# A change to a kernel

A Trainium2 kernel in raw Bass. Each change is traced through the code before it is run; then its result is given, and at the end why.

## The inputs

From the reference program:

~~~python
D_MODEL = 1024
BATCH = 1
SEQ = 256
DEPTH = 2
DEC_BATCH = 8
DEC_SEQ = 8
PAST_LEN = 1024
PAGE_SIZE = 128
N_EVEN = (DEPTH + 1) // 2
N_ODD = DEPTH // 2
D_A = D_MODEL // 2
DH_A = 64
H_A = D_A // DH_A
R_DECAY = 64
R_ICLR = 64
R_GATE = 128
A_PROJ = 3 * D_A + R_DECAY + R_ICLR + R_GATE
GN_EPS = 64e-5
D_B = D_MODEL // 2
H_B = 4
C_B = D_B // H_B
CHUNK = 128
D_C = D_MODEL // 2
H_C = 8
DH_C = D_C // H_C
CONV_W = 4
LRU_C = 8.0
D_D = D_MODEL // 2
H_D = 8
DH_D = D_D // H_D
DILATED = ((128, 1), (512, 4), (2048, 16))
WINDOW_MAX = 2048
ATT_BLOCK = 128
N_BUCKETS = 32
BUCKET_MAX_DIST = WINDOW_MAX
NEG_BIG = -1e30
N_GROUPS = 4
EXP_PER_GROUP = 4
N_EXPERTS = N_GROUPS * EXP_PER_GROUP
TOP_K_INNER = 2
D_EXPERT = 512
NORM_EPS = 1e-6
kernel_name = 'hybrid_rwkv7_gmlp_rglru_dilated_hmoe_step'
~~~

The reference program's inputs, by name, type and shape:

~~~text
x_prompt: float32 [1, 256, 1024]
x_sample: float32 [8, 8, 1024]
state_wkv: float32 [1, 8, 8, 64, 64]
state_shift: float32 [1, 8, 1792]
state_conv: float32 [1, 8, 3, 512]
state_rglru: float32 [1, 8, 512]
cache_k: float32 [1, 8, 1024, 8, 64]
cache_v: float32 [1, 8, 1024, 8, 64]
norm_mix: float32 [2, 1024]
norm_ffn: float32 [2, 1024]
norm_final: float32 [1024]
w_in_even: float32 [1, 1024, 2816]
w_out_even: float32 [1, 1024, 1024]
shift_mu: float32 [1, 1792]
decay_w0: float32 [1, 512]
decay_up: float32 [1, 64, 512]
iclr_a0: float32 [1, 512]
iclr_up: float32 [1, 64, 512]
gate_up: float32 [1, 128, 512]
key_k: float32 [1, 512]
key_a: float32 [1, 512]
bonus_r_k: float32 [1, 8, 64]
lnx_g: float32 [1, 512]
lnx_b: float32 [1, 512]
sgu_norm_g: float32 [1, 512]
sgu_norm_b: float32 [1, 512]
sgu_w: float32 [1, 4, 128, 128]
sgu_b: float32 [1, 4, 128]
w_in_odd: float32 [1, 1024, 2560]
w_out_odd: float32 [1, 1024, 1024]
conv_w: float32 [1, 4, 512]
conv_b: float32 [1, 512]
rgate_w: float32 [1, 8, 64, 64]
rgate_b: float32 [1, 512]
igate_w: float32 [1, 8, 64, 64]
igate_b: float32 [1, 512]
lru_lambda: float32 [1, 512]
rel_bias: float32 [32, 8]
router_group_w: float32 [2, 1024, 4]
router_group_b: float32 [2, 4]
router_expert_w: float32 [2, 1024, 16]
router_expert_b: float32 [2, 16]
exp_w_gate: float32 [2, 16, 1024, 512]
exp_w_up: float32 [2, 16, 1024, 512]
exp_w_down: float32 [2, 16, 512, 1024]
~~~

## The kernel

This version passes the check below. Parts that the changes do not touch are left out, as marked.

~~~python
from collections import namedtuple
from contextlib import ExitStack
import concourse.bass as bass
from concourse import mybir
F32 = mybir.dt.float32
F32R = mybir.dt.float32r
ALU = mybir.AluOpType
ACT = mybir.ActivationFunctionType
AX = mybir.AxisListType.X
P = 128
D = 1024
KT = D // P
TP = 256
NB, NS = 8, 8
TS = NB * NS
T = TP + TS
HT = 4
A_TILES = 14
NE = 16
CHUNK_ELEMS = 2048
C = 64
# ... lines 22 to 28 left out
MOE_CHUNKS = NE * EXPERT_CHUNKS
# ... lines 30 to 50 left out
    at, out = 0, {}
# ... lines 52 to 85 left out
PCOL, NPARAM = columns(PARAMS)
CCOL, NCONST = columns(CONSTS)
def phase(c):
    return max(at for at in PHASES if at <= c)
# ... lines 90 to 105 left out
def decoder_layers(nc, ins, outs, stop=None):
    with ExitStack() as ctx:
# ... lines 108 to 110 left out
        def S(name):
            if name not in made:
                made[name] = ctx.enter_context(nc.semaphore(name))
            return made[name]
        xt = sb("xt", [P, KT, T])
        h32 = sb("h32", [P, KT, T])
# ... lines 117 to 122 left out
        small = sb("small", [P, 380])
        ARENA = 22144
        ARENA_AT = 229344 - 4 * ARENA
        def overlay(name, at, shape, dt):
            return nc.alloc_sbuf_tensor_at(name, shape, dt, offset=ARENA_AT + 4 * at)
# ... lines 128 to 142 left out
        ps = ctx.enter_context(nc.psum_tensor("ps", [P, 8, 512], F32))
        def const(name, rows=P):
# ... lines 145 to 164 left out
        ident, ones, head_ones = const("ident"), const("ones"), const("head_ones")
# ... lines 166 to 170 left out
        eps_norm = small[:, 324:325]
# ... lines 172 to 187 left out
        def heads_of(at, n=64, low=False):
            v = w_space[:, at:at + 8 * n] if low else arena[:, at:at + 8 * n]
            return v.rearrange("p (s t) -> p s t", s=8)
        def work_set(at, low=False):
# ... lines 192 to 214 left out
        gates_tok, rstd_tok = gates_rstd[:, :, 0:16], gates_rstd[:, :, 16:17]
        sums_sq = state_flat[:, 243:249].rearrange("p (h a) -> p h a", h=2)
        rms_base, rms_root = state_flat[:, 249:252], state_flat[:, 252:255]
# ... lines 218 to 221 left out
        def next_reads(eng, ins_):
            steps[0] += 1
            ins_.then_inc(S("vector_step"), 1)
            eng.wait_ge(S("vector_step"), steps[0])
# ... lines 226 to 232 left out
        def load_chunk(eng, c):
            if RAW_LAST[c] is not None:
                eng.wait_ge(S("w_lo_made"), RAW_LAST[c] + 1)
            eng.dma_start(raw_chunk(c), ins["stream"][c]).then_inc(S(f"raw_loaded{RAW_SLOT[c]}"), 16)
# ... lines 237 to 248 left out
        def tile_product(eng, bank, slot, m, x_hi, x_lo, follow=False):
            hi, lo = (v(slot).rearrange("p (m k n) -> p m k n", m=2, k=KT) for v in (hi_slot, lo_slot))
            for k in range(KT):
                if follow and k % 4 == 0:
                    eng.wait_ge(S("norm_lo"), k // 4 + 1)
# ... lines 254 to 259 left out
        def norm_act(eng, i, split, ready=None, between=None):
            for q in range(4):
                if ready is not None:
                    eng.wait_ge(S(ready[0]), ready[1] + 2 * q + 2)
                eng.activation(squares(i)[:, 2 * q:2 * q + 2, :], xt[:, 2 * q:2 * q + 2, :], ACT.Square).then_inc(S("norm_sq"), 1)
            if between is not None:
                between()
            norm_root(eng, i)
            if split:
                norm_split_hi(eng, i)
        def norm_root(eng, i):
            eng.wait_ge(S("norm_ms"), i + 1)
            eng.activation(s_root, ps[:, 0, 0:T], ACT.Sqrt, bias=eps_norm, scale=1.0 / D).then_inc(S("norm_root"), 1)
        def norm_split_hi(eng, i):
            for q in range(2):
                eng.wait_ge(S("norm_h"), KT * i + 4 * (q + 1))
                eng.activation(h_hi[:, 4 * q:4 * q + 4, :], h32[:, 4 * q:4 * q + 4, :], ACT.Copy).then_inc(S("norm_hi"), 1)
        def norm_pe(eng, i):
            for k in range(KT):
                if k % 2 == 0:
                    eng.wait_ge(S("norm_sq"), 4 * i + k // 2 + 1)
                mm = eng.matmul(ps[:, 0, 0:T], ones, squares(i)[:, k, :], start=(k == 0), stop=(k == KT - 1))
            mm.then_inc(S("norm_ms"), 1)
        def norm_dve(eng, i, weight, split):
            eng.wait_ge(S("norm_root"), i + 1)
            eng.reciprocal(s_rstd, s_root).then_inc(S("norm_rstd"), 1)
            eng.wait_ge(S("norm_rstd"), i + 1)
            for k in range(KT):
                eng.scalar_tensor_tensor(h32[:, k, :], xt[:, k, :], par(weight, k), s_rstd, ALU.mult, ALU.mult).then_inc(S("norm_h"), 1)
            if split:
                norm_split_lo(eng, i)
        def norm_split_lo(eng, i):
            for q in range(2):
                eng.wait_ge(S("norm_hi"), 2 * i + q + 1)
                eng.tensor_tensor(h_lo[:, 4 * q:4 * q + 4, :], h32[:, 4 * q:4 * q + 4, :],
                                  h_hi[:, 4 * q:4 * q + 4, :], ALU.subtract).then_inc(S("norm_lo"), 1)
        def half_product(eng, bank, slot, m, x_hi, x_lo, k0, start, stop):
            hi, lo = (v(slot).rearrange("p (k n) -> p k n", k=4) for v in (hi_slot, lo_slot))
            cols = slice(P * m, P * m + P)
# ... lines 299 to 303 left out
        def dense_products(eng, at):
            def chunk_ready(c, it):
                eng.wait_ge(S("w_lo_made"), c + 1 + (0 if it is None else EXPERT_CHUNKS * it))
# ... lines 307 to 315 left out
            def up(c, e, it=None):
                more = 0 if it is None else 2 * HT * it
                for half in range(2):
                    chunk_ready(c + half, it)
                    for m in range(HT):
                        if e % NE and half == 0:
                            eng.wait_ge(S("down_added"), 2 * HT * e - 3 + m + more)
                        mm = half_product(eng, 4 + m, W_RING + (c - at + half) % 2, m, h_hi, h_lo, 4 * half, half == 0, half == 1)
                        mm.then_inc(S("tile_done"), 1)
            def down(c, e, it=None):
                eng.wait_ge(S("hid_lo_made"), e + 1 + (0 if it is None else it))
                for half in range(2):
                    chunk_ready(c + half, it)
                    for m in range(HT):
                        if half and (e + 1) % NE:
                            eng.wait_ge(S("down_added"), 2 * HT * e + m + 1 + (0 if it is None else 2 * HT * it))
                        elif half:
                            eng.wait_ge(S("final_added"), KT * (e // NE) + m + 1)
                        mm = half_product(eng, 4 + m, W_RING + (c - at + half) % 2, m, hid_hi, hid_lo, 0, True, True)
                        mm.then_inc(S("tile_done"), 1)
            return gate, up, down
        def front_pe(eng, layer, i):
# ... lines 338 to 356 left out
            elif i == HT + 1:
                eng.wait_ge(taken, HT + 1)
                logits(HT)
                bias = params[0:20, PCOL[f"router_b{layer}"][0]:][:, 0:1]
# ... lines 361 to 402 left out
        def dense_pe(eng, layer, at):
            ni, e0 = 1 + 2 * layer, NE * layer
            gate, up, down = dense_products(eng, at)
            norm_pe(eng, ni)
            for q in range(2):
                eng.wait_ge(S("norm_lo"), 2 * ni + q + 1)
            gate(at, e0)
            up(at + 2, e0)
            eng.wait_ge(S("gates_tok"), layer + 1)
            eng.wait_ge(S("silu_made"), HT * e0 + HT)
            for i, (a, b) in enumerate(((0, 128), (128, 256), (256, 320))):
                mm = eng.transpose(ps[0:16, 0, a:b], gates_tok[0:b - a, i, :], ident[0:b - a, 0:b - a])
            mm.then_inc(S("gates_back"), 1)
            eng.wait_ge(S("gates_ch"), layer + 1)
            for e in range(NE):
                if e >= 3:
                    eng.wait_ge(S("gate_rows"), 16 * layer + e - 2)
                eng.matmul(ps[:, 1 + e % 3, 0:T], ident[0:16, e:e + 1].broadcast_to((16, P)), gates_ch,
                           start=True, stop=True).then_inc(S("gate_bc"), 1)
            eng.wait_ge(S("gate_rows"), 16 * layer + NE)
            with eng.Fori(0, NE - 1) as it:
                gate(at + 4, e0 + 1, it)
# ... lines 425 to 430 stand in the diff
            first, second = HALF_BANKS[layer]
            if layer:
                tensor_did(eng, "s_out3")
                eng.activation(small[:, 327:328], eps_norm, ACT.Sqrt)
                eng.wait_ge(S("value_stored"), 16)
                eng.wait_ge(S("rows_stored"), 48)
# ... lines 437 to 439 left out
            def squared(n):
                a, b = TOKEN_TILES[n % 3]
                eng.wait_ge(S("x_turned"), 6 * layer + n + 1)
                eng.activation(tok_lo[n // 3][0:b - a, n % 3, :], ps[0:b - a, first[n % 3], :], ACT.Square, accum_out=sums_sq[0:b - a, n // 3, n % 3:n % 3 + 1])\
                   .then_inc(S("squared"), 1)
            def high(n):
                a, b = TOKEN_TILES[n % 3]
                eng.activation(tok_hi[0:b - a, n % 3, 512 * (n // 3):512 * (n // 3) + 512], ps[0:b - a, first[n % 3], :], ACT.Copy).then_inc(S("tok_high"), 1)
            eng.wait_ge(S("sums_set"), layer + 1)
            for n in range(3):
                squared(n)
# ... lines 451 to 461 left out
            eng.wait_ge(S("rms_base"), layer + 1)
            for i, (a, b) in enumerate(TOKEN_TILES):
                eng.wait_ge(S("squared"), 6 * layer + 4 + i)
                eng.activation(rms_root[0:b - a, i:i + 1], sums_sq[0:b - a, 1, i:i + 1], ACT.Sqrt, bias=rms_base[0:b - a, i:i + 1], scale=1.0 / D)\
                   .then_inc(S("rms_root"), 1)
# ... lines 467 to 478 left out
        def dense_split_hi(eng, at, c, it=None):
# ... lines 480 to 483 left out
        def dense_split_lo(eng, at, c, it=None):
            eng.wait_ge(S("w_hi_made"), c + 1 + (0 if it is None else EXPERT_CHUNKS * it))
            n = W_RING + (c - at) % 2
            eng.tensor_tensor(lo_slot(n), raw_chunk(c), hi_slot(n), ALU.subtract).then_inc(S("w_lo_made"), 1)
        def dense_act(eng, layer, at):
            ni, e0 = 1 + 2 * layer, NE * layer
# ... lines 490 to 492 left out
            def silu(e, it=None):
                if e:
                    eng.wait_ge(S("hid_lo_made"), e + (0 if it is None else it))
                for m in range(HT):
                    eng.wait_ge(S("tile_done"), tile(at + 1 if it is None else at + 5, m) + (0 if it is None else EXPERT_TILES * it))
# ... lines 498 to 500 left out
            def hidden(e, it=None):
                eng.wait_ge(S("hid_made"), e + 1 + (0 if it is None else it))
# ... lines 503 to 517 left out
            for name, n in (("route_kept", 4), ("x_hi_made", 8), ("y_hi_kept", 8)):
                eng.sem_inc(S(name), n)
        def front_dve(eng, layer, at, i):
# ... lines 521 to 526 left out
            elif i == HT + 1:
                for n in range(3):
                    token_low(eng, layer, n)
                eng.wait_ge(S("squared"), 6 * layer + 3)
                eng.tensor_scalar(rms_base, sums_sq[:, 0, :], 1.0 / D, 1e-6, ALU.mult, ALU.add).then_inc(S("rms_base"), 1)
# ... lines 532 to 539 left out
        def moe_dve(eng, layer, at):
# ... lines 541 to 547 left out
            eng.wait_ge(S("rms_root"), 3 * layer + 3)
            next_reads(eng, eng.reciprocal(rstd_tok, rms_root.unsqueeze(2)))
            raw_tok, bias = ps[:, second[0], 0:60].rearrange("p (a b) -> p a b", a=3), ps[:, second[0], 64:84]
# ... lines 551 to 569 left out
            for i, (a, b) in enumerate(TOKEN_TILES):
                n = b - a
                eng.tensor_tensor(select_r[0:n, i, :].rearrange("p (g s) -> p g s", g=4), places[0:n, :].unsqueeze(1).broadcast_to((n, 4, P)),
                                  rb[0:n, i, 4:8].unsqueeze(2).broadcast_to((n, 4, P)), ALU.is_equal).then_inc(S("select_made"), 1)
# ... lines 574 to 619 left out
        def dense_dve(eng, layer, at):
            ni, e0 = 1 + 2 * layer, NE * layer
            expert_choice(eng, layer)
            expert_gates(eng, layer)
            eng.sem_inc(S("gates_tok"), 1)
            norm_dve(eng, ni, f"norm_ffn{layer}", True)
            def gated(e, it=None):
                at_e = T * (e - e0) + (0 if it is None else T * it)
                g = gate_all[:, bass.ds(at_e, T)] if it is not None else gate_all[:, at_e:at_e + T]
                eng.wait_ge(S("silu_made"), HT * (e + 1) + (0 if it is None else HT * it))
                eng.tensor_tensor(hid[:, :, :], hid[:, :, :], g.unsqueeze(1).broadcast_to((P, HT, T)), ALU.mult)\
                   .then_inc(S("gated"), 1)
            def hidden(e, it=None):
                more = 0 if it is None else it
                eng.wait_ge(S("gated"), e + 1 + more)
                eng.wait_ge(S("tile_done"), tile(at + 3 if it is None else at + 9, 3) + (0 if it is None else EXPERT_TILES * it))
# ... lines 636 to 638 left out
            def add_down(e, it=None, c=None):
                done = "down_added" if it is not None else "final_added"
                for m in range(2 * HT):
                    more = 0 if it is None else 2 * HT * it
                    eng.wait_ge(S("tile_done"), tile(at + MOE_CHUNKS - 2 if it is None else at + 6, m) + (0 if it is None else EXPERT_TILES * it))
                    if e > e0 or it is not None:
                        v = 2 * HT * (e - 1) + m + 1
                        if v > 0:
                            eng.wait_ge(S("down_added"), v + more)
                    eng.tensor_tensor(xt[:, m, :], xt[:, m, :], ps[:, 4 + m % HT, 0:T], ALU.add).then_inc(S(done), 1)
# ... lines 649 to 652 left out
            eng.wait_ge(S("gate_rows"), 16 * layer + NE)
# ... lines 654 to 664 left out
            eng.sem_inc(S("down_added"), KT)
            for name, n in (("x_lo_made", 8), ("y_kept", 8)):
                eng.sem_inc(S(name), n)
# ... lines 668 to 670 left out
        TOKEN_TILES = ((0, 128), (128, 256), (256, 320))
        flag = small[:, 378:379].bitcast(mybir.dt.int32)
        tok_hi = overlay("tok_hi", 0, [P, 3, D], F32R)
        tok_lo = [overlay("tok_lo0", 14336 - LOW, [P, 3, 512], F32R), overlay("tok_lo1", 20096, [P, 3, 512], F32R)]
        select_r = overlay("select_r", 3072, [P, 3, 4 * P], F32R)
        select = select_r[:, :, :].bitcast(F32).rearrange("p i (g s) -> p i g s", g=4)
        places = take(4608, P)
        sum_ops = overlay("sum_ops", 4736, [P, 2 * P], F32R)
        ones_r, tri_r = sum_ops[:, 0:P], sum_ops[:, P:2 * P]
        PG = T + NE + 1
        slot_gates = take(5248, 4, NE + 1)
        HALF_BANKS = (((4, 5, 6, 7), (0, 1, 2, 3)), ((0, 1, 2, 3), (4, 5, 6, 7)))
        y_hi, y_lo = y_parts[:, 0, :], y_parts[:, 1, :]
        slot_rows = [(hid_hi if g < 2 else hid_lo)[:, :, :].rearrange("p a b -> p (a b)")[:, 512 + T * (g % 2):512 + T * (g % 2) + T] for g in range(4)]
        x_more = [h32_r[:, 512 * i:512 * i + 512] for i in range(5)]
        x_more.append(overlay("x_last", 4736, [P, 512], F32R)[:, :])
        x_hi, x_lo = ([v[:, :, :].rearrange("p a b -> p (a b)")[:, 512 * k:512 * k + 512] for k in range(5)] + x_more[3 * n:3 * n + 3]
                      for n, v in enumerate((h_hi, h_lo)))
        h_tok_hid = hid[:, :, :].rearrange("p a b -> p (a b)")[:, 0:512]
# ... lines 690 to 695 stand in the diff
            e0 = NE * layer
            def product(c, q, bank, between=None):
                slots = slice(P * q, P * q + P)
                for n in range(2):
                    eng.wait_ge(S("x_lo_made"), KT * layer + 4 * n + 4)
                    eng.wait_ge(S("w_lo_made"), c + n + 1)
# ... lines 702 to 709 left out
                    if n == 0 and between is not None:
                        between()
            def turn(e):
                eng.wait_ge(S("hid_made"), e0 + e + 1)
                if e0 + e:
                    eng.wait_ge(S("hid_lo_made"), e0 + e)
# ... lines 716 to 722 stand in the diff
                        eng.wait_ge(S("y_kept"), 2 * (4 * layer + e // 4 - 1) + n + 1)
                    eng.wait_ge(S("w_lo_made"), c + n + 1)
                    hi, lo = (v(W_SLOT[c + n]).rearrange("p (k n) -> p k n", k=4) for v in (hi_slot, lo_slot))
                    out = ps[:, DOWN_BANK + n, :]
                    for k in range(HT):
                        eng.matmul(out, ht_hi[:, k, :], hi[:, k, :], start=(e % 4 == 0 and k == 0), stop=False)
# ... lines 729 to 734 stand in the diff
                    cols = slice(P * k, P * k + P)
                    eng.matmul(ps[:, k, :], tok_hi[0:b - a, i, cols], select_r[0:b - a, i, :], start=(i == 0), stop=False)
                    mm = eng.matmul(ps[:, k, :], tok_lo[k // HT][0:b - a, i, P * (k % HT):P * (k % HT) + P], select_r[0:b - a, i, :], start=False, stop=(i == 2))
                    if i == 2:
                        mm.then_inc(S("gathered"), 1)
                eng.wait_ge(S("tok_low"), 6 * layer + 6)
# ... lines 741 to 747 left out
            def scatter(q, ks):
                for k in ks:
                    eng.wait_ge(S("y_kept"), 2 * (4 * layer + q) + k // 4 + 1)
                    if k >= 3 and q == 3:
                        eng.wait_ge(S("final_added"), KT * layer + k - 2)
                    elif k >= 3:
                        eng.wait_ge(S("down_added"), 2 * HT * e0 + 32 * q + 4 * (k - 2))
                    out = ps[:, MOVE_BANK + k % 3, 0:T]
                    eng.matmul(out, y_hi[:, P * k:P * k + P], slot_rows[q], start=True, stop=False)
                    eng.matmul(out, y_lo[:, P * k:P * k + P], slot_rows[q], start=False, stop=True).then_inc(S("moved"), 1)
            def place_rows(g):
                eng.wait_ge(S("x_lo_made"), KT * layer + g + 2)
                eng.wait_ge(S("gates_tok"), layer + 1)
                for i, (a, b) in enumerate(TOKEN_TILES):
                    eng.transpose(ps[:, 1 + g, a:b], select[0:b - a, i, g, :], ident[0:b - a, 0:b - a])
                for i, (a, b) in enumerate(TOKEN_TILES):
# ... lines 764 to 767 left out
            for e in range(NE):
                q, i = e // 4, e % 4
                c = expert_chunk(at, e)
                if e0 + e:
                    eng.wait_ge(S("silu_made"), HT * (e0 + e))
                product(c, q, GATE_BANK, (lambda: turn(e - 1)) if e else None)
                if e:
                    down(c + 2, e - 1)
                if e0 + e:
                    eng.wait_ge(S("hid_made"), e0 + e)
                if e == 0:
                    for g in range(1, 4):
                        place_rows(g)
                    eng.wait_ge(S("route_kept"), 4 * layer + 4)
# ... lines 782 to 791 stand in the diff
            e0 = NE * layer
            def hid_split(e):
                eng.wait_ge(S("hid_turned"), e0 + e + 1)
                eng.activation(ht_hi, ps[:, TURN_BANK, :].rearrange("p (k n) -> p k n", k=HT), ACT.Copy).then_inc(S("hid_hi_made"), 1)
            def y_keep(q, half):
                c = expert_chunk(at, 4 * q + 4) + 2 if q < 3 else at + MOE_CHUNKS - 2
                eng.wait_ge(S("tile_done"), tiles_through(c + half))
                if q and half == 0:
                    eng.wait_ge(S("moved"), 32 * layer + 8 * q)
                eng.activation(y_hi[:, 512 * half:512 * half + 512], ps[:, DOWN_BANK + half, :], ACT.Copy).then_inc(S("y_hi_kept"), 1)
            def gathered_hi(k):
                eng.wait_ge(S("gathered"), KT * layer + k + 1)
                eng.activation(x_hi[k], ps[:, k, :], ACT.Identity, bias=zero, scale=par(f"norm_ffn{layer}", k)).then_inc(S("x_hi_made"), 1)
            def route_kept(g):
                eng.wait_ge(S("turned_route"), 4 * layer + g + 1)
                eng.activation(slot_rows[g], ps[:, 1 + g, 0:T], ACT.Copy)
                eng.activation(slot_gates[:, g, :], ps[:, 1 + g, T:PG], ACT.Copy).then_inc(S("route_kept"), 1)
# ... lines 809 to 819 left out
            eng.wait_ge(S("route_kept"), 4 * layer + 4)
            for e in range(NE):
# ... lines 822 to 830 left out
                eng.activation(h_tok_hid, ps[:, GATE_BANK, :], ACT.Silu, scale=slot_gates[:, q, NE:NE + 1]).then_inc(S("silu_made"), HT)
# ... lines 832 to 840 left out
            hid_split(NE - 1)
            y_keep(3, 0)
            y_keep(3, 1)
            for name, n in (("norm_sq", 4), ("norm_root", 1), ("norm_hi", 2), ("gates_ch", 1), ("gate_rows", NE)):
                eng.sem_inc(S(name), n)
        def sorted_dve(eng, layer, at):
            e0 = NE * layer
            def hid_split(e):
                eng.wait_ge(S("hid_hi_made"), e0 + e + 1)
                eng.tensor_tensor(ht_lo, ps[:, TURN_BANK, :].rearrange("p (k n) -> p k n", k=HT), ht_hi, ALU.subtract).then_inc(S("hid_lo_made"), 1)
            def add(q, ks):
                for k in ks:
                    eng.wait_ge(S("moved"), 32 * layer + 8 * q + k + 1)
                    mm = eng.tensor_tensor(xt[:, k, :], xt[:, k, :], ps[:, MOVE_BANK + k % 3, 0:T], ALU.add)
                    if q < 3:
                        mm.then_inc(S("down_added"), 4)
                    else:
                        mm.then_inc(S("final_added"), 1)
            def y_keep_lo(q, half):
                eng.wait_ge(S("y_hi_kept"), 2 * (4 * layer + q) + half + 1)
                cols = slice(512 * half, 512 * half + 512)
                eng.tensor_tensor(y_lo[:, cols], ps[:, DOWN_BANK + half, :], y_hi[:, cols], ALU.subtract).then_inc(S("y_kept"), 1)
# ... lines 863 to 868 stand in the diff
            expert_gates(eng, layer)
            eng.tensor_tensor(gates_tok, gates_tok, rstd_tok.broadcast_to((P, 3, 16)), ALU.mult).then_inc(S("gates_tok"), 1)
            for k in range(4, KT):
                gathered_lo(k)
            split_lo(eng, at + 2)
            split_lo(eng, at + 3)
            for e in range(NE):
# ... lines 876 to 881 left out
                last = at + MOE_CHUNKS
# ... lines 883 to 891 left out
                    split_lo(eng, n)
                eng.wait_ge(S("silu_made"), HT * (e0 + e + 1))
                eng.wait_ge(S("tile_done"), tiles_through(c + (5 if e else 3)))
                eng.scalar_tensor_tensor(h_tok_hid, h_tok_hid, slot_gates[:, q, e:e + 1], ps[:, UP_BANK, :], ALU.mult, ALU.mult).then_inc(S("hid_made"), 1)
                for n in todo[5:]:
                    split_lo(eng, n)
# ... lines 898 to 907 stand in the diff
                if i % 2 == 0:
                    eng.wait_ge(S("w_lo_made"), c + 1)
                if i >= 8:
                    eng.wait_ge(S(f"{n}_taken"), i - 7)
                mm = tile_product(eng, i % 8, W_SLOT[c], i % 2, h_hi, h_lo)
                mm.then_inc(S("tile_done"), 1)
        def out_proj_act(eng, at, done=0):
            for c in range(done, OUT_CHUNKS):
                split_hi(eng, at + c)
        def out_proj_dve(eng, n, at, done=0):
            for c in range(done, 2):
                split_lo(eng, at + c)
            for i in range(KT):
                eng.wait_ge(S("tile_done"), tile(at, i))
                eng.tensor_tensor(xt[:, i, :], xt[:, i, :], ps[:, i, 0:T], ALU.add).then_inc(S(f"{n}_taken"), 1)
# ... lines 923 to 927 left out
        def prompt_sample(v, lead=0):
            return v[:, 0:TP], v[:, TP:T].rearrange("p (b s) -> p b s", b=NB)
# ... lines 930 to 933 left out
        def mix0_act(eng):
            eng.wait_ge(S("constants_set"), 2)
            for q in range(4):
                eng.wait_ge(S(f"x_loaded{q // 2}"), 16)
                eng.activation(squares(0)[:, 2 * q:2 * q + 2, :], xt[:, 2 * q:2 * q + 2, :], ACT.Square).then_inc(S("norm_sq"), 1)
# ... lines 939 to 950 left out
            def sgu_squares():
                eng.wait_ge(S("mix0_vector"), MIX0_VECTOR["sgu_centred"])
                eng.activation(sq_gv, gv, ACT.Square).then_inc(S("sgu_sq"), 1)
            def decay():
                for j in range(HT):
                    eng.wait_ge(S("lora_done"), j + 1)
                    eng.activation(s1[:, j, :], ps[:, 4 + j, 0:T], ACT.Sigmoid, bias=par("decay_w0", j)).then_inc(S("decay_sig"), 1)
            def iclr():
                for j in range(HT):
                    eng.wait_ge(S("lora_done"), HT + j + 1)
                    eng.activation(s4[:, j, :], ps[:, 4 + j, 0:T], ACT.Sigmoid, bias=par("iclr_a0", j)).then_inc(S("iclr_made"), 1)
            def key_squares():
                for j in range(HT):
                    eng.wait_ge(S("shift_mixed"), K_MIXED - HT + j + 1)
                    eng.activation(s6[:, j, :], K_T[:, j, :], ACT.Square, scale=par("key_k", j)).then_inc(S("kk_sq"), 1)
            def key_factor():
                eng.wait_ge(S("iclr_made"), HT)
                for j in range(HT):
                    eng.activation(s5[:, j, :], s4[:, j, :], ACT.Identity, bias=key_left[:, j:j + 1], scale=par("key_a", j)).then_inc(S("key_factor"), 1)
            def roots_made():
                eng.wait_ge(S("mix0_vector"), MIX0_VECTOR["roots_in"])
                eng.activation(roots, roots, ACT.Sqrt).then_inc(S("roots_made"), 1)
            def decays(i):
                eng.wait_ge(S("mix0_vector"), MIX0_VECTOR["log_prev"])
                to, src, scale = ((s3, s2, -0.6065306597126334), (s1, s1, -0.6065306597126334), (s2, s2, 0.6065306597126334))[i]
                eng.activation(to, src, ACT.Exp, scale=scale).then_inc(S("decays_made"), 1)
            def vn_shifted():
                eng.wait_ge(S("mix0_vector"), MIX0_VECTOR["vn_scaled"])
                for j in range(HT):
                    eng.activation(gv[:, j, :], gv[:, j, :], ACT.Identity, bias=par("sgu_b", j)).then_inc(S("vn_made"), 1)
# ... lines 981 to 990 left out
            for n, i in enumerate(IN0_ORDER):
                eng.wait_ge(S("tile_done"), tile(AT_IN0, n))
                out = ps[:, IN0_BANK[n], 0:T]
                if i < A_TILES:
                    eng.activation(shift_out[:, i, :], ps[:, IN0_BANK[n], TP - 1:T:NS], ACT.Copy)
                    eng.activation(xs[:, i, :], out, ACT.Identity, bias=zero, scale=mu_left[:, i:i + 1]).then_inc(S("in0_taken"), 1)
                elif i < A_TILES + HT:
                    eng.activation(gu[:, i - A_TILES, :], out, ACT.Gelu_apprx_tanh).then_inc(S("in0_taken"), 1)
                else:
                    eng.activation(gv[:, i - A_TILES - HT, :], out, ACT.Gelu_apprx_tanh).then_inc(S("in0_taken"), 1)
# ... lines 1001 to 1029 left out
            eng.activation(gn_root, ps[:, 0, 0:24], ACT.Sqrt, bias=eps_gn, scale=1.0 / 64).then_inc(S("gn_root"), 1)
# ... lines 1031 to 1033 left out
        def mix0_dve(eng):
            eng.memset(small[:, 0:60], 0.0).then_inc(S("constants_set"), 1)
# ... lines 1036 to 1072 left out
            def roots_turned():
                eng.wait_ge(S("roots_made"), 1)
                eng.reciprocal(rinv, roots).then_inc(S("mix0_vector"), 1)
# ... lines 1076 to 1153 left out
            eng.reciprocal(gn_rinv, gn_root).then_inc(S("mix0_vector"), 1)
# ... lines 1155 to 1170 left out
            for i in range(KT):
                eng.wait_ge(S("tile_done"), tile(AT_OUT0, i))
                eng.tensor_tensor(xt[:, i, :], xt[:, i, :], ps[:, OUT0_BANK[i], 0:T], ALU.add).then_inc(S("out0_taken"), 1)
# ... lines 1174 to 1191 left out
        def mix0_pe(eng):
# ... lines 1193 to 1200 left out
            eng.wait_ge(S("norm_rstd"), 1)
            warm(3)
            for k in range(KT):
                eng.wait_ge(S("norm_h"), k + 1)
# ... lines 1205 to 1246 left out
            def gated():
                eng.wait_ge(S("mix0_vector"), MIX0_VECTOR["sgu_masked"])
                eng.wait_ge(S("vn_tok_made"), 3)
                for j in range(HT):
                    for i in range(2):
                        eng.matmul(ps[:, 4 + j, P * i:P * i + P], vn_tok[:, i, P * j:P * j + P], sw[:, j, :], start=True, stop=True)
                    eng.matmul(ps[:, 4 + j, TP:T], vn_tok[0:TS, 2, P * j:P * j + P], sw8[:, j, :], start=True, stop=True).then_inc(S("gated_sums"), 1)
# ... lines 1254 to 1291 left out
            eng.wait_ge(S("y_made"), 5)
# ... lines 1293 to 1295 left out
            eng.wait_ge(S("y_lo"), 1)
# ... lines 1297 to 1349 left out
        def wkv_pe(eng):
# ... lines 1351 to 1366 left out
            def turn(g, bank, v):
                a = C * parts(g)[0][0]
                rows = C * len(parts(g))
                for j in range(HT):
                    mm = eng.transpose(ps[0:rows, bank, P * j:P * j + P], v[:, j, a:a + rows], ident)
                mm.then_inc(S(f"wkv_product{g}"), 1)
            def turn_rows(bank, high, low):
                for j in range(HT):
                    eng.transpose(ps[:, bank, P * j:P * j + P], high[:, j, T - P:T], ident)
                for j in range(HT):
                    mm = eng.transpose(ps[0:TS, bank, P * j:P * j + P], low[:, j, TP:T], ident)
                mm.then_inc(S("wkv_product2"), 1)
# ... lines 1379 to 1573 left out
        def wkv_act(eng):
            def copy(g, name, bank, to, rows=None):
                rows = rows or C * len(parts(g))
# ... lines 1577 to 1672 left out
            def add(g, n):
                w, r = SETS[g], rows_of(g)
                product_ready(eng, g, *(f"{k}{n}" for k in ("xy" if n < 6 else "x")))
                sum_ready(eng, g, "pp", "qq", *([f"a{n - 1}"] if n > 2 else []))
                if n < 6:
                    eng.tensor_tensor(w.pq[0:r], w.pq[0:r], ps[0:r, X_BANK[g]:X_BANK[g] + 2, :], ALU.add).then_inc(S(f"wkv_sum{g}"), 1)
                else:
                    pp = w.pp[0:r].rearrange("p s t -> p (s t)")
                    eng.tensor_tensor(pp, pp, ps[0:r, X_BANK[g], :], ALU.add).then_inc(S(f"wkv_sum{g}"), 1)
# ... lines 1682 to 1703 left out
                eng.tensor_tensor(y, y, ps[:, bank, 0:256].rearrange("p (j t) -> p j t", j=HT), ALU.add).then_inc(S("y_made"), 1)
# ... lines 1705 to 1752 left out
            eng.tensor_tensor(h_lo[:, 4:8, :], gu, h_hi[:, 4:8, :], ALU.subtract).then_inc(S("y_lo"), 1)
# ... lines 1754 to 1830 left out
        def mix1_act(eng):
# ... lines 1832 to 1927 left out
            eng.activation(lru_m, lru_m, ACT.Sqrt).then_inc(S("mix1_scalar"), 1)
# ... lines 1929 to 1937 left out
            eng.activation(h_hi[:, 0:4, :], gy, ACT.Copy).then_inc(S("y_hi"), 1)
            vector_did(eng, "p_kept3")
            eng.activation(h_hi[:, 4:8, 0:TP], q1[:, :, 0:TP], ACT.Copy).then_inc(S("y_hi"), 1)
            vector_did(eng, "attn_out3")
            eng.activation(h_hi[:, 4:8, TP:T], q1[:, :, TP:T], ACT.Copy).then_inc(S("y_hi"), 1)
        def mix1_dve(eng):
# ... lines 1944 to 1951 left out
            eng.wait_ge(S("norm_lo"), 6)
# ... lines 1953 to 2136 left out
            eng.wait_ge(S("y_hi"), 2)
            eng.tensor_tensor(h_lo[:, 0:4, :], gy, h_hi[:, 0:4, :], ALU.subtract).then_inc(S("y_lo"), 1)
            for n, cols in enumerate((slice(0, TP), slice(TP, T))):
                vector_did(eng, "p_kept3")
                vector_did(eng, "attn_out3")
                eng.wait_ge(S("y_hi"), n + 3)
                eng.tensor_tensor(h_lo[:, 4:8, cols], q1[:, :, cols], h_hi[:, 4:8, cols], ALU.subtract).then_inc(S("y_lo"), 1)
        def mix1_pe(eng):
# ... lines 2145 to 2150 left out
            eng.wait_ge(S("norm_rstd"), 3)
            for k in range(KT):
                eng.wait_ge(S("norm_h"), 2 * KT + k + 1)
                warm(3)
            eng.wait_ge(S("norm_lo"), 6)
# ... lines 2156 to 2309 left out
            eng.wait_ge(S("y_lo"), 2)
            for i in range(HT):
                out1_rows(eng, i, (0, 1, 2, 3), True, False)
            eng.wait_ge(S("y_lo"), 4)
# ... lines 2314 to 2328 left out
        def mix1_pool(eng):
            eng.wait_ge(S("bias_loaded"), 64)
            eng.wait_ge(S("norm_lo"), 6)
# ... lines 2332 to 2335 left out
        def _(eng):
            for q in range(2):
                eng.dma_start(xt[:, 4 * q:4 * q + 4, :], ins["x"][:, 4 * q:4 * q + 4, :]).then_inc(S(f"x_loaded{q}"), 16)
            eng.dma_start(consts[:, 0:2 * P], ins["consts"][:, 0:2 * P]).then_inc(S("norm_loaded"), 16)
            eng.dma_start(params[:, :], ins["params"]).then_inc(S("norm_loaded"), 16)
            for c in range(2):
                load_chunk(eng, c)
            for to, name in ((router[:, :, :, :], "router"), (shift0, "shift0"), (lora, "lora"), (sw, "sgu_w"), (sw8, "sgu_w8")):
                eng.dma_start(to, ins[name]).then_inc(S("small_loaded"), 16)
            eng.dma_start(consts[:, 2 * P:NCONST], ins["consts"][:, 2 * P:NCONST]).then_inc(S("small_loaded"), 16)
            eng.dma_start(sbias, ins["sgu_bias"].broadcast_to((P, HT, T))).then_inc(S("small_loaded"), 16)
            for c in range(2, RAW_RING):
                load_chunk(eng, c)
            eng.dma_start(swkv, ins["wkv0"]).then_inc(S("wkv0_loaded"), 16)
# ... lines 2350 to 2357 left out
            for to, name in ((lru_w, "lru_gates"), (conv0, "conv0"), (lru0, "lru0")):
                eng.dma_start(to, ins[name]).then_inc(S("lru_loaded"), 16)
            for to, name in ((bias_p, "bias_prompt"), (bias_s, "bias_sample")):
                eng.dma_start(to, ins[name]).then_inc(S("bias_loaded"), 16)
            for n in range(KV_RING):
                load_kv(eng, n)
            for to, name in ((count_p, "count_prompt"), (count_s, "count_sample")):
                eng.dma_start(to, ins[name]).then_inc(S("bias_loaded"), 16)
# ... lines 2366 to 2372 left out
                load_kv(eng, n)
            load_chunk(eng, AT_OUT1 + 1)
            for n in range(4 * KV_RING, len(KV_UNITS)):
                load_kv(eng, n)
            for c in range(AT_OUT1 + RAW_RING, AT_MOE1 + RAW_RING):
                load_chunk(eng, c)
# ... lines 2379 to 2388 stand in the diff
            out_proj_act(eng, AT_OUT0, 2)
            moe_act(eng, 0, AT_MOE0)
# ... lines 2391 to 2397 stand in the diff
            moe_dve(eng, 0, AT_MOE0)
# ... lines 2399 to 2412 stand in the diff
            eng.wait_ge(S("norm_loaded"), 32)
            eng.wait_ge(S("small_loaded"), 16 * 7)
            rows, at = router[:, :, :, :].rearrange("p l k n -> p (l k) n"), PCOL["norm_ffn0"][0]
            eng.tensor_tensor(rows, rows, params[:, at:at + 2 * KT].unsqueeze(2).broadcast_to((P, 2 * KT, 20)), ALU.mult).then_inc(S("router_scaled"), 1)
            eng.wait_ge(S("vn_made"), HT)
            eng.dma_start(outs["chunk_v"], gv[:, :, TP:T]).then_inc(S("chunk_v_stored"), 16)
            eng.wait_ge(S("in0_taken"), IN0_ORDER.index(A_TILES - 3) + 1)
            eng.dma_start(outs["shift"], shift_out).then_inc(S("shift_stored"), 16)
            eng.wait_ge(S("state_made"), 5)
            eng.dma_start(outs["wkv_p"], state[:, :, :]).then_inc(S("states_stored"), 16)
            eng.wait_ge(S("sample_state"), HT)
            eng.wait_ge(S("states_stored"), 16)
            eng.dma_start(outs["wkv_s"], swkv).then_inc(S("states_stored"), 16)
            mix1_pool(eng)
            eng.wait_ge(S("in1_taken"), V_DONE)
            eng.dma_start(outs["value"], v1).then_inc(S("value_stored"), 16)
            eng.dma_start(outs["key"], k1).then_inc(S("rows_stored"), 16)
            eng.wait_ge(S("mix1_vector"), MIX1_VECTOR["xc_made"])
            eng.dma_start(outs["conv"], conv_out).then_inc(S("rows_stored"), 16)
            eng.wait_ge(S("mix1_vector"), MIX1_VECTOR["lru_kept"])
            eng.dma_start(outs["lru"], lru_out).then_inc(S("rows_stored"), 16)
# ... lines 2434 to 2440 left out
        at, n = CCOL[name]
# ... lines 2442 to 2478 left out
def lay_out(inputs):
# ... lines 2480 to 2495 left out
    for layer, at in enumerate((AT_MOE0, AT_MOE1)):
        for e in range(NE):
# ... lines 2498 to 2501 left out
            d = at + MOE_CHUNKS - 2 if e == NE - 1 else at + EXPERT_CHUNKS * (e + 1)
            w = g["exp_w_down"][layer, e]
            for n in range(2):
                stream[d + n] = w[:, 512 * n:512 * n + 512].reshape(HT, P, 512).transpose(1, 0, 2).reshape(P, CHUNK_ELEMS)
# ... lines 2506 to 2508 left out
        at, n = PCOL[name]
# ... lines 2510 to 2514 left out
    put("norm_final", col(g["norm_final"]))
    for name, key in (("shift_mu", "shift_mu"), ("decay_w0", "decay_w0"), ("iclr_a0", "iclr_a0"), ("key_k", "key_k"),
                      ("key_a", "key_a"), ("bonus", "bonus_r_k"), ("lnx_g", "lnx_g"), ("lnx_b", "lnx_b"),
                      ("sgu_g", "sgu_norm_g"), ("sgu_b", "sgu_norm_b"), ("conv_b", "conv_b"), ("rgate_b", "rgate_b"),
                      ("igate_b", "igate_b"), ("lambda", "lru_lambda")):
        put(name, col(g[key][0].reshape(-1)))
# ... lines 2521 to 2526 stand in the diff
    a["wkv0"] = g["state_wkv"][0].reshape(NB, HT, 2, 64, 64).transpose(2, 4, 1, 0, 3).reshape(P, HT, NB, 64)
    a["sgu_w"] = g["sgu_w"][0].transpose(2, 0, 1)
    a["sgu_w8"] = np.tile(g["sgu_w"][0][:, :NS, :NS].transpose(2, 0, 1), (NB, 1, NB))
    a["sgu_bias"] = np.concatenate([np.tile(g["sgu_b"][0], (1, 2)), np.tile(g["sgu_b"][0][:, :NS], (1, NB))], 1)[None]
    a["conv0"] = g["state_conv"][0].transpose(2, 0, 1).reshape(HT, P, NB, 3).transpose(1, 0, 2, 3)
    a["lru0"] = g["state_rglru"][0].T.reshape(HT, P, NB).transpose(1, 0, 2)
    gate = np.zeros((P, 2, HT, P), np.float32)
    for n, key in enumerate(("rgate_w", "igate_w")):
        for h in range(8):
            o = 64 * (h % 2)
            gate[o:o + 64, n, h // 2, o:o + 64] = g[key][0, h]
# ... lines 2538 to 2541 left out
    full = full.reshape(2, P, TP, 8).transpose(1, 3, 0, 2)
    a["bias_prompt"] = np.concatenate([full[:, :, 0, :P], full[:, :, 1]], 2)
    m = multiplicity(q - k).reshape(2, P, TP).transpose(1, 0, 2)
# ... lines 2545 to 2547 left out
    far = np.arange(PAST - NEAR).reshape(-1, 16)[:, :8].reshape(-1)
    old = np.concatenate([far, np.arange(PAST - NEAR, PAST)])
    dist = np.concatenate([PAST + s - old[None], np.tile(s - np.arange(TS)[None] % NS, (1, 4))], 1)
    a["bias_sample"] = rel[bucket(np.maximum(dist, 0)), head]
    own = np.concatenate([np.arange(TS)[None] // NS == 2 * p + (r // 64)[:, None] for p in range(4)], 1)
    a["count_sample"] = multiplicity(np.where(np.concatenate([np.ones((P, OLD_KEYS), bool), own], 1), dist, -1))
    for name, rows in (("far", far), ("near", old[FAR:])):
        n = len(rows)
# ... lines 2556 to 2566 stand in the diff
    wkv_s = o["wkv_s"].reshape(2, 64, HT, NB, 64).transpose(3, 2, 0, 4, 1).reshape(1, NB, 8, 64, 64)
    return (y[None, :TP], y[TP:].reshape(NB, NS, D), wkv_p, shift[None, :1], conv[None, None, :3], lru[None, :1],
            k[:TP].reshape(1, 1, TP, 8, 64), v[:TP].reshape(1, 1, TP, 8, 64),
            wkv_s, shift[None, 1:], rows(o["chunk_v"]).reshape(1, NB, NS, 512), conv[3:].reshape(1, NB, 3, 512),
            lru[None, 1:], k[TP:].reshape(1, NB, NS, 8, 64), v[TP:].reshape(1, NB, NS, 8, 64))
def kernel(**inputs):
    import numpy as np
# ... lines 2574 to 2577 left out
    ins = {n[3:]: nc.dram_tensor(n, v.shape, F32, kind="ExternalInput").ap() for n, v in arrays.items()}
    outs = {n: nc.dram_tensor(f"out_{n}", s, F32, kind="ExternalOutput").ap() for n, s in OUTS.items()}
    decoder_layers(nc, ins, outs)
    r = run_bass_kernel_spmd(nc, [arrays], core_ids=[0])
    return tuple(np.ascontiguousarray(v) for v in gather({n: r.results[0][f"out_{n}"] for n in OUTS}))
~~~

## The check

Each version is built for the chip and then run in the instruction-level simulator with its race detector on. The run must end, and the outputs must be finite and agree with the reference within bounds. A version can fail by a data race, a semaphore race, a deadlock, NaN or inf, wrong values, a read of memory that it has not written, or a refusal by the build. The simulator fills memory that was never written with NaN and refuses most reads of bytes that still belong to an earlier tile.

## Change 1, to the kernel above

~~~diff
--- before.py
+++ after.py
@@ -425,6 +425,11 @@
                 down(at + 6, e0, it)
                 up(at + 8, e0 + 1, it)
             down(at + MOE_CHUNKS - 2, e0 + NE - 1)
+            if layer:
+                eng.wait_ge(S("final_added"), 2 * KT)
+                for n in range(2):
+                    for i in range(3):
+                        turn_rows(eng, i, n, True).then_inc(S("rows_done"), 1)
             for name, n in (("turned_route", 4), ("gathered", 8), ("hid_turned", NE), ("moved", 32)):
                 eng.sem_inc(S(name), n)
         def moe_act(eng, layer, at):
@@ -690,6 +695,14 @@
         ht_hi, ht_lo = (v[:, :, :].rearrange("p a b -> p (a b)")[:, 0:512].rearrange("p (k n) -> p k n", k=HT) for v in (hid_hi, hid_lo))
         GATE_BANK, UP_BANK, TURN_BANK, DOWN_BANK, MOVE_BANK = 0, 1, 2, 3, 5
         SCATTERED = ((), (0, 1, 2), (3, 4, 5), (6, 7))
+        FINAL_BANK = ((5, 6), (7, 0), (1, 2))
+        final_w, y_rows = overlay("final_w", 0, [P, D], F32)[:, :], overlay("y_rows", D, [P, 3, D], F32)[:, :, :]
+        def turn_rows(eng, i, n, stop=False):
+            a, b = TOKEN_TILES[i]
+            for k in range(HT):
+                mm = eng.matmul(ps[0:b - a, FINAL_BANK[i][n], P * k:P * k + P], xt[:, HT * n + k, a:b], ident, start=(k == 0),
+                                stop=(stop and k == HT - 1), skip_group_check=True)
+            return mm
         def expert_chunk(at, e):
             return at + (EXPERT_CHUNKS * e - 2 if e else 0)
         def sorted_pe(eng, layer, at):
@@ -716,7 +729,7 @@
                 for f in range(HT):
                     mm = eng.transpose(ps[:, TURN_BANK, P * f:P * f + P], h_tok_hid[:, P * f:P * f + P], ident)
                 mm.then_inc(S("hid_turned"), 1)
-            def down(c, e):
+            def down(c, e, between=None):
                 eng.wait_ge(S("hid_lo_made"), e0 + e + 1)
                 for n in range(2):
                     if e % 4 == 0 and 4 * layer + e // 4:
@@ -729,6 +742,8 @@
                         eng.matmul(out, ht_hi[:, k, :], lo[:, k, :], start=False, stop=False)
                         mm = eng.matmul(out, ht_lo[:, k, :], hi[:, k, :], start=False, stop=(e % 4 == 3 and k == HT - 1))
                     mm.then_inc(S("tile_done"), 4)
+                    if n == 0 and between is not None:
+                        between()
             def gather():
                 def part(k, i):
                     a, b = TOKEN_TILES[i]
@@ -782,10 +797,26 @@
                 product(c + (4 if e else 2), q, UP_BANK)
                 if q and i < 3:
                     scatter(q - 1, SCATTERED[i + 1])
-            turn(NE - 1)
-            down(at + MOE_CHUNKS - 2, NE - 1)
-            eng.wait_ge(S("down_added"), 2 * HT * e0 + 96)
-            scatter(3, range(KT))
+            if layer == 0:
+                turn(NE - 1)
+                down(at + MOE_CHUNKS - 2, NE - 1)
+                eng.wait_ge(S("down_added"), 2 * HT * e0 + 96)
+                scatter(3, range(KT))
+            else:
+                eng.wait_ge(S("down_added"), 2 * HT * e0 + 96)
+                for i, n in ((0, 0), (0, 1), (1, 0)):
+                    turn_rows(eng, i, n)
+                turn(NE - 1)
+                for i, n in ((1, 1), (2, 0)):
+                    turn_rows(eng, i, n)
+                down(at + MOE_CHUNKS - 2, NE - 1, lambda: turn_rows(eng, 2, 1))
+                for n in range(2):
+                    eng.wait_ge(S("y_kept"), 2 * (4 * layer + 3) + n + 1)
+                    cols = slice(512 * n, 512 * n + 512)
+                    for i, (a, b) in enumerate(TOKEN_TILES):
+                        out = ps[0:b - a, FINAL_BANK[i][n], :]
+                        eng.matmul(out, slot_rows[3][:, a:b], y_hi[:, cols], start=False, stop=False, skip_group_check=True)
+                        eng.matmul(out, slot_rows[3][:, a:b], y_lo[:, cols], start=False, stop=True, skip_group_check=True).then_inc(S("rows_done"), 1)
             for name, n in (("norm_ms", 1), ("gates_back", 1), ("gate_bc", NE)):
                 eng.sem_inc(S(name), n)
         def sorted_act(eng, layer, at):
@@ -863,6 +894,7 @@
             def gathered_lo(k):
                 eng.wait_ge(S("x_hi_made"), KT * layer + k + 1)
                 eng.scalar_tensor_tensor(x_lo[k], ps[:, k, :], par(f"norm_ffn{layer}", k), x_hi[k], ALU.mult, ALU.subtract).then_inc(S("x_lo_made"), 1)
+            eng.sem_inc(S("gated"), NE)
             expert_choice(eng, layer)
             for k in range(4):
                 gathered_lo(k)
@@ -898,10 +930,36 @@
             hid_split(NE - 1)
             y_keep_lo(3, 0)
             y_keep_lo(3, 1)
-            add(3, range(KT))
+            if layer == 0:
+                add(3, range(KT))
+            else:
+                eng.sem_inc(S("final_added"), KT)
             eng.sem_inc(S("down_added"), 32)
-            for name, n in (("norm_rstd", 1), ("norm_h", KT), ("norm_lo", 2), ("gated", NE)):
+            for name, n in (("norm_rstd", 1), ("norm_h", KT), ("norm_lo", 2)):
                 eng.sem_inc(S(name), n)
+        def final_act(eng):
+            eng.activation(small[:, 327:328], eps_norm, ACT.Sqrt)
+            for n in range(6):
+                a, b = TOKEN_TILES[n % 3]
+                eng.wait_ge(S("rows_done"), n + 1)
+                eng.activation(h_tok_hid[0:b - a, :], ps[0:b - a, FINAL_BANK[n % 3][n // 3], :], ACT.Square,
+                               accum_out=sums_sq[0:b - a, n // 3, n % 3:n % 3 + 1]).then_inc(S("squared"), 1)
+            eng.wait_ge(S("rms_base"), 3)
+            for i, (a, b) in enumerate(TOKEN_TILES):
+                eng.wait_ge(S("squared"), 16 + i)
+                eng.activation(rms_root[0:b - a, i:i + 1], sums_sq[0:b - a, 1, i:i + 1], ACT.Sqrt, bias=rms_base[0:b - a, i:i + 1], scale=1.0 / D)\
+                   .then_inc(S("rms_root"), 1)
+        def final_dve(eng):
+            eng.wait_ge(S("squared"), 15)
+            eng.tensor_scalar(rms_base, sums_sq[:, 0, :], 1.0 / D, 1e-6, ALU.mult, ALU.add).then_inc(S("rms_base"), 1)
+            eng.wait_ge(S("final_w_loaded"), 16)
+            for i, (a, b) in enumerate(TOKEN_TILES):
+                eng.wait_ge(S("rms_root"), 7 + i)
+                next_reads(eng, eng.reciprocal(rstd_tok[0:b - a, i, :], rms_root[0:b - a, i:i + 1]))
+                for n in range(2):
+                    cols = slice(512 * n, 512 * n + 512)
+                    eng.scalar_tensor_tensor(y_rows[0:b - a, i, cols], ps[0:b - a, FINAL_BANK[i][n], :], rstd_tok[0:b - a, i, :], final_w[0:b - a, cols],
+                                             ALU.mult, ALU.mult).then_inc(S("y_made"), 1)
         def project_pe(eng, n, at, chunks):
             for i in range(2 * chunks):
                 c = at + i // 2
@@ -2379,10 +2437,13 @@
             eng.wait_ge(S("out1_taken"), 1)
             for c in range(AT_MOE1 + RAW_RING, STREAM):
                 load_chunk(eng, c)
-            for q in range(2):
-                eng.wait_ge(S("norm_h"), 4 * KT + 4 * q + 4)
-                eng.dma_start(outs["y"][:, 4 * q:4 * q + 4, :], h32[:, 4 * q:4 * q + 4, :]).then_inc(S("y_stored"), 16)
-            eng.wait_ge(S("y_stored"), 32)
+            for name, n in (("gathered", 2 * KT), ("route_kept", 8), ("gated", 2 * NE)):
+                eng.wait_ge(S(name), n)
+            eng.dma_start(final_w, ins["final_w"].broadcast_to((P, D))).then_inc(S("final_w_loaded"), 16)
+            for i, (a, b) in enumerate(TOKEN_TILES):
+                eng.wait_ge(S("y_made"), 2 * i + 2)
+                eng.dma_start(outs["y"][0:b - a, i, :], y_rows[0:b - a, i, :]).then_inc(S("y_stored"), 16)
+            eng.wait_ge(S("y_stored"), 48)
         @block.scalar
         def _(eng):
             mix0_act(eng)
@@ -2391,7 +2452,7 @@
             mix1_act(eng)
             out_proj_act(eng, AT_OUT1, 2)
             moe_act(eng, 1, AT_MOE1)
-            norm_act(eng, 4, False, ("final_added", KT))
+            final_act(eng)
         @block.vector
         def _(eng):
             mix0_dve(eng)
@@ -2399,14 +2460,13 @@
             mix1_dve(eng)
             out_proj_dve(eng, "out1", AT_OUT1, 2)
             moe_dve(eng, 1, AT_MOE1)
-            norm_dve(eng, 4, "norm_final", False)
+            final_dve(eng)
         @block.tensor
         def _(eng):
             mix0_pe(eng)
             moe_pe(eng, 0, AT_MOE0)
             mix1_pe(eng)
             moe_pe(eng, 1, AT_MOE1)
-            norm_pe(eng, 4)
         @block.gpsimd
         def _(eng):
             eng.memset(hid_hi[:, 0, :].bitcast(F32), 1.0).then_inc(S("warm_set"), 1)
@@ -2521,6 +2581,7 @@
     put("conv_w", np.concatenate([col(g["conv_w"][0, i]) for i in range(4)], 1))
     a["params"] = p
     a["consts"] = lay_consts()
+    a["final_w"] = g["norm_final"].reshape(1, D)
     a["router"] = np.stack([stack(np.concatenate([g["router_group_w"][l], g["router_expert_w"][l]], 1)) for l in range(2)], 1)
     a["shift0"] = g["state_shift"][0].T.reshape(A_TILES, P, NB).transpose(1, 0, 2)
     a["lora"] = np.stack([np.concatenate([g["decay_up"][0], g["iclr_up"][0]], 0), g["gate_up"][0]], 1)
@@ -2556,11 +2617,12 @@
         a[f"k_{name}"] = g["cache_k"][0][:, rows].reshape(NB, n, HT, 2, 64).transpose(0, 3, 4, 2, 1).reshape(NB, P, HT * n)
         a[f"v_{name}"] = g["cache_v"][0][:, rows].reshape(NB, n // P, P, 512).transpose(0, 2, 1, 3).reshape(NB, P, n // P * 512)
     return {n: np.ascontiguousarray(v) for n, v in a.items()}
-OUTS = {"y": (P, KT, T), "shift": (P, A_TILES, 9), "wkv_p": (P, HT, 64), "wkv_s": (P, HT, NB, 64), "chunk_v": (P, HT, TS),
+OUTS = {"y": (P, 3, D), "shift": (P, A_TILES, 9), "wkv_p": (P, HT, 64), "wkv_s": (P, HT, NB, 64), "chunk_v": (P, HT, TS),
         "conv": (P, HT, 27), "lru": (P, HT, 9), "key": (P, HT, T), "value": (P, HT, T)}
 def gather(o):
     rows = lambda v: v.transpose(2, 1, 0).reshape(v.shape[2], -1)
-    y, k, v = rows(o["y"]), rows(o["key"]), rows(o["value"])
+    y = o["y"].transpose(1, 0, 2).reshape(3 * P, D)[:T]
+    k, v = rows(o["key"]), rows(o["value"])
     shift, lru = rows(o["shift"]), rows(o["lru"])
     conv = rows(o["conv"])
     wkv_p = o["wkv_p"].reshape(2, 64, HT, 64).transpose(2, 0, 3, 1).reshape(1, 1, 8, 64, 64)
~~~

### Trace

1. Hunks in order.
 - `dense_pe`: for layer 1, a wait on `final_added` ≥ 16, then six `turn_rows`, each incrementing `rows_done`.
 - Definitions: `FINAL_BANK` (banks 5, 6, 7, 0, 1, 2), `final_w` at arena 0..1024, `y_rows` at 1024..4096, and `turn_rows`.
 - `down` gains a `between` callback.
 - `sorted_pe` tail: layer 1 transposes `xt` into the final banks and adds the last expert group there as rows, with no `scatter(3)`.
 - `sorted_dve`: `gated` sem_inc moves to the front; `add(3)` becomes a sem_inc of `final_added` for layer 1.
 - New `final_act` and `final_dve`, using `squared`, `rms_base`, `rms_root`, `y_made`, `final_w_loaded`.
 - Sync queue: loads `final_w`, then stores `y_rows` under `y_made`. The calls of norm 4 are replaced.
 - Host: `final_w`, a new shape for `y`, and a new `gather`.

2. `turn_rows` accumulation bits. For one (i, n), k = 0 has `start=True` and k = 1..3 have `start=False`, in the same bank at columns 0, 128, 256, 384. Can the first clear be harmful? The Trainium skill (PSUM) says that the first matmul clears the bits of the whole 2 KiB bank over the written quadrants. Columns 128..511 are then clear and the next three overwrite. The later `slot_rows[3]` matmuls with `start=False` find set bits and add. Each (i, n) has its own bank, so no other group is cleared. Shapes: `xt[:, HT * n + k, a:b]` is [128, b-a], `ident` is [128, 128], output [b-a, 128]. The tail has lhsT [128, b-a] and moving `y_hi[:, cols]` of 512 columns, one bank. Correct.

3. Are the banks free in the sorted tail? `eng.wait_ge(S("down_added"), 2 * HT * e0 + 96)` is 224 at layer 1: 128 from layer 0, plus 3 × 8 adds of 4. Thus the adds reading banks 5, 6, 7 are finished before the first three calls. Bank 0 is written after `turn(NE - 1)`, which waits for `hid_made` = 32; that increment follows the Silu read of `GATE_BANK` and is attached to the DVE read of `UP_BANK`, so banks 0 and 1 are free. Bank 2 is written in the callback, after `down` waited for `hid_lo_made` = 32, the second reader of `TURN_BANK`. Banks 3 and 4 are not in `FINAL_BANK`. Closed.

4. `xt` contents. By `down_added` 224 the first three groups are in `xt`; the fourth goes directly into PSUM. Then `y_kept` ≥ 15 and 16 guard `y_hi` and `y_lo`: layer 0 leaves 8, and group 3 is the seventh and eighth of layer 1. In the dense path `final_added` ≥ 16 is 8 + 8, after every add into `xt`. That also frees banks 5, 6, 7 of the last down product.

5. `rows_done` order. Both paths go n outer, i inner, six increments. `final_act` trip 0 waits for 1 and reads `FINAL_BANK[0][0]`; trip 3 waits for 4 and reads `FINAL_BANK[0][1]`; trip 5 waits for 6 and reads `FINAL_BANK[2][1]`, with `b - a` = 64. These match. `h_tok_hid` was last read by `turn(15)`, earlier on TensorE than any `rows_done`; matmuls complete in program order per the Trainium skill (TensorE).

6. Statistics counts. `squared` rises by 6 per layer, so 12 before the end: waits 15 and 16 + i are the first three and each later one. `rms_base` reaches 3. `rms_root` is 6 after two layers, so 7 + i fits. `rms_base` is overwritten only after DVE has waited for `rms_root` 6, the last ACT reads of it as bias. `sums_sq` rows 64..127 of the third column are read by the full-height `tensor_scalar`; they rest on the setting behind `sums_set`, whose lines are left out. The reciprocal into `rstd_tok` goes through `next_reads`, so the scalar operand is fresh. Its step counter across the runtime branches rests on left-out lines.

7. `final_w` load. The DMA writes arena 0..1024, which `tok_hi` holds. It waits `gathered` 16, `route_kept` 8, `gated` 32. Sorted: `gathered` 16 ends the `tok_hi` reads, and `route_kept` 8 follows `place_rows`, which waited for `gates_tok`. Dense: the last `gated` multiply is what brings `gated` to 32. The moved sem_inc is safe for sorted execution, since the printed waits on `gated` are in the dense path and here. DVE reads it after `final_w_loaded` 16.

8. `y_rows` stores. The producer is `final_dve`: per tile two `scalar_tensor_tensor` with `.then_inc(S("y_made"), 1)`. The consumer waits `eng.wait_ge(S("y_made"), 2 * i + 2)`, values 2, 4, 6. Does `y_made` start at zero here? `S` returns `made[name]`, one semaphore per name for the whole kernel. The name is already used: mix 0's DVE code has `eng.tensor_tensor(y, y, ...).then_inc(S("y_made"), 1)`, and `mix0_pe` has `eng.wait_ge(S("y_made"), 5)`. TensorE can go past that wait only with at least five increments, long before layer 1. No printed line clears the semaphore, and the other counters here continue across layers (`squared` from 12, `rms_root` from 6), while this one is taken from 0.

9. Trace of the store. At the end of mix 0 `y_made` ≥ 5. After issuing the `final_w` load the sync queue meets wait 2: passed at once. Wait 4: passed at once. Wait 6 passes at the latest on the first final DVE write if the old count is 5. So `outs["y"][:, 0]` and `[:, 1]` are read from `y_rows` while the sorted path is still running its experts, or in the dense path before the normalisation, and DVE writes those bytes later. No other wait lies between: `gathered`, `route_kept` and `gated` say nothing about `final_dve`. Tile 2 is read before its own two writes too.

10. What is seen? Elements 1024..2048 held `tok_hi` tile 1, written earlier in full, so an unwritten read is not the first sign. The DMA read and the DVE write of the same SBUF bytes are unordered, and the DMA takes stale data. A detector of races meets that before the comparison of values; the values would also be wrong.

11. Remaining places. The host `y` reshape `transpose(1, 0, 2).reshape(3 * P, D)[:T]` puts token 128·i + p in row order, and rows 320 up are dropped. `y_stored` 48 is three stores. `scalar_tensor_tensor` has one PSUM tensor input and one SBUF input, both at partition 0: legal.

12. Weighing. Banks, accumulation and the other counters close. The reuse of `y_made`, already at five or more, defeats the waits for 2 and 4 on every schedule, so the output DMAs race with the DVE writes of `y_rows`. The forecast is a data race on `y_rows`, with wrong values behind it.

Verdict before the run: it fails with a data race (chance of passing: 4 in 100).

### Result

The version read memory that it had not written, or went out of bounds.

~~~text
RuntimeError: Attempt to read data for sbuf tensor y_rows_72 (id: 38) accessed memory that's potentially conflicting with
  - tok_hi_65 (line 127, 
~~~

## Why change 1 failed

Another version passed the same check. Against the failing version:

~~~diff
--- before.py
+++ after.py
@@ -942,7 +942,7 @@
             for n in range(6):
                 a, b = TOKEN_TILES[n % 3]
                 eng.wait_ge(S("rows_done"), n + 1)
-                eng.activation(h_tok_hid[0:b - a, :], ps[0:b - a, FINAL_BANK[n % 3][n // 3], :], ACT.Square,
+                eng.activation(y_rows[0:b - a, n % 3, 512 * (n // 3):512 * (n // 3) + 512], ps[0:b - a, FINAL_BANK[n % 3][n // 3], :], ACT.Square,
                                accum_out=sums_sq[0:b - a, n // 3, n % 3:n % 3 + 1]).then_inc(S("squared"), 1)
             eng.wait_ge(S("rms_base"), 3)
             for i, (a, b) in enumerate(TOKEN_TILES):
@@ -959,7 +959,7 @@
                 for n in range(2):
                     cols = slice(512 * n, 512 * n + 512)
                     eng.scalar_tensor_tensor(y_rows[0:b - a, i, cols], ps[0:b - a, FINAL_BANK[i][n], :], rstd_tok[0:b - a, i, :], final_w[0:b - a, cols],
-                                             ALU.mult, ALU.mult).then_inc(S("y_made"), 1)
+                                             ALU.mult, ALU.mult).then_inc(S("y_scaled"), 1)
         def project_pe(eng, n, at, chunks):
             for i in range(2 * chunks):
                 c = at + i // 2
@@ -2441,7 +2441,7 @@
                 eng.wait_ge(S(name), n)
             eng.dma_start(final_w, ins["final_w"].broadcast_to((P, D))).then_inc(S("final_w_loaded"), 16)
             for i, (a, b) in enumerate(TOKEN_TILES):
-                eng.wait_ge(S("y_made"), 2 * i + 2)
+                eng.wait_ge(S("y_scaled"), 2 * i + 2)
                 eng.dma_start(outs["y"][0:b - a, i, :], y_rows[0:b - a, i, :]).then_inc(S("y_stored"), 16)
             eng.wait_ge(S("y_stored"), 48)
         @block.scalar
~~~

The wait before the output stores was already met. `S(name)` returns one semaphore per name, and mix 0 increments `y_made` on the vector queue, where the tensor queue waits `eng.wait_ge(S("y_made"), 5)`. Layer 1's tensor work lies behind that wait, so the count is at least 5 before `gathered` can reach 16. After issuing the `final_w` load, the sync queue meets `eng.wait_ge(S("y_made"), 2 * i + 2)` with values 2 and 4, and both pass at once.

`y_rows` starts at arena element 1024, so its tile 0 is 1024..2048 and tile 1 is 2048..3072. Both lie in `tok_hi`, which spans 0..3072. Nothing had yet written tile 0 as `y_rows`, so the first store read bytes still owned by `tok_hi`. The stores are the only printed reads of `y_rows`. The deciding rule is the check's own: most reads of bytes that still belong to an earlier tile are refused, and the message shows that this one was.

The second and third hunks replace the name with `y_scaled`, which printed code increments only at the two final writes of each tile. This cures the order. The first hunk moves the Square output into `y_rows`; the message does not need it, and without it the result is not run.

A chip would be harmed too: the store would send old `tok_hi` data, and no later store corrects `outs["y"]`.

The trace in hindsight. Steps 8 and 9 found the fault; step 10 chose the wrong symptom. It says "Elements 1024..2048 held `tok_hi` tile 1, written earlier in full, so an unwritten read is not the first sign." That assumed bytes written under one name count as written for any other. The check's text says most reads of bytes that still belong to an earlier tile are refused, and the overlays show `tok_hi` as that owner until `final_dve` writes. The refusal comes at the early read itself; the racing write need not have occurred. Step 12 repeated the error by forecasting a race with wrong values behind it.

Step 5 cleared the Square output into `h_tok_hid` from the sorted path alone and left out the dense path's readers of `hid`. The passing version no longer writes there, and whether that write was a fault is not run. The trace named no second fault.

To carry over. When a change adds waits on a semaphore taken by name, look for earlier increments of that name and start the count from them. If an early wait guards an overlay, ask which name last wrote the bytes, since this check can refuse the early read itself; the racing write need not have occurred.
